# A change to a kernel

A Trainium2 kernel in Tile for eight cores. Each change is traced through the code before it is run; then its result is given, and at the end why.

## The reference

~~~python
import math
import jax, jax.numpy as jnp
from jax import lax
import numpy as np
D_MODEL = 1024
BATCH = 1
SEQ = 256
DEPTH = 2
N_EVEN = (DEPTH + 1) // 2
N_ODD = DEPTH // 2
D_FF = 2816
N_MOD = 9
EPS = 1e-6
ATT_HEADS = 4
ATT_QK_DIM = 64
ATT_V_DIM = 2 * ATT_QK_DIM
QK_COLS = ATT_HEADS * 2 * ATT_QK_DIM
ATT_WIDTH = ATT_HEADS * ATT_V_DIM
Q_BLOCK = 128
POOL_WINDOWS = (2, 4, 8, 16)
POOL_GROUPS = len(POOL_WINDOWS)
POOL_WIDTH = D_MODEL // 2
POOL_GROUP_DIM = POOL_WIDTH // POOL_GROUPS
AB_IN_WIDTH = 2 * QK_COLS + ATT_WIDTH + POOL_WIDTH
MIX_WIDTH = ATT_WIDTH + POOL_WIDTH
CONV_WIDTH = D_MODEL
CONV_K = 3
kernel_name = "hybrid_diffattn_pool_shortconv_macaron_adaln"
def rmsnorm(x, g):
    xf = x.astype(jnp.float32)
    y = xf * lax.rsqrt(jnp.mean(xf * xf, axis=-1, keepdims=True) + EPS)
    return (y * g.astype(jnp.float32)).astype(x.dtype)
def modulated_norm(x, g, shift, scale):
    return rmsnorm(x, g) * (1 + scale) + shift
def swiglu(h, wg, wu, wd):
    return (jax.nn.silu(h @ wg) * (h @ wu)) @ wd
def diff_attention(q1, q2, k1, k2, v, lam):
    b, h, s, _ = q1.shape
    nb = s // Q_BLOCK
    scale = ATT_QK_DIM ** -0.5
    kpos = jnp.arange(s)
    def blocks(q):
        return q.reshape(b, h, nb, Q_BLOCK, q.shape[-1]).transpose(2, 0, 1, 3, 4)
    def one_block(args):
        qa, qb, i = args
        qpos = i * Q_BLOCK + jnp.arange(Q_BLOCK)
        mask = kpos[None, :] <= qpos[:, None]
        def probs(q, k):
            sc = jnp.einsum('bhqd,bhkd->bhqk', q, k).astype(jnp.float32) * scale
            sc = jnp.where(mask, sc, -jnp.inf)
            return jax.nn.softmax(sc, axis=-1)
        w = probs(qa, k1) - lam * probs(qb, k2)
        return jnp.einsum('bhqk,bhkd->bhqd', w.astype(v.dtype), v)
    out = lax.map(one_block, (blocks(q1), blocks(q2), jnp.arange(nb)))
    return out.transpose(1, 2, 0, 3, 4).reshape(b, h, s, v.shape[-1])
def multiscale_pool(u, pool_w, pool_scale):
    b, s, _ = u.shape
    uf = u.astype(jnp.float32).reshape(b, s, POOL_GROUPS, POOL_GROUP_DIM)
    cs = jnp.cumsum(uf, axis=1)
    t = jnp.arange(s)
    outs = []
    for g, w in enumerate(POOL_WINDOWS):
        csg = cs[:, :, g]
        lagged = jnp.pad(csg, ((0, 0), (w, 0), (0, 0)))[:, :s]
        cnt = jnp.minimum(t + 1, w).astype(jnp.float32)[None, :, None]
        outs.append((csg - lagged) / cnt - uf[:, :, g])
    d = jnp.stack(outs, axis=2)
    y = jnp.einsum('bsgc,gcd->bsgd', d, pool_w.astype(jnp.float32))
    y = y.reshape(b, s, POOL_WIDTH) * pool_scale.astype(jnp.float32)
    return y.astype(u.dtype)
def attn_pool_mixer(h, layer_idx, w_in, qk_g, lq1, lk1, lq2, lk2, subln_g, pool_w, pool_scale, w_out):
    b, s, _ = h.shape
    proj = h @ w_in
    q, k, v, u = jnp.split(proj, [QK_COLS, 2 * QK_COLS, 2 * QK_COLS + ATT_WIDTH], axis=-1)
    q = rmsnorm(q.reshape(b, s, ATT_HEADS, 2, ATT_QK_DIM), qk_g[0]).transpose(0, 2, 3, 1, 4)
    k = rmsnorm(k.reshape(b, s, ATT_HEADS, 2, ATT_QK_DIM), qk_g[1]).transpose(0, 2, 3, 1, 4)
    v = v.reshape(b, s, ATT_HEADS, ATT_V_DIM).transpose(0, 2, 1, 3)
    lam_init = 0.8 - 0.6 * math.exp(-0.3 * layer_idx)
    f32 = jnp.float32
    lam = (jnp.exp(jnp.sum(lq1.astype(f32) * lk1.astype(f32)))
           - jnp.exp(jnp.sum(lq2.astype(f32) * lk2.astype(f32))) + lam_init)
    o = diff_attention(q[:, :, 0], q[:, :, 1], k[:, :, 0], k[:, :, 1], v, lam)
    o = rmsnorm(o, subln_g) * (1 - lam_init)
    o = o.transpose(0, 2, 1, 3).reshape(b, s, ATT_WIDTH)
    p = multiscale_pool(u, pool_w, pool_scale)
    return jnp.concatenate([o, p], axis=-1) @ w_out
def short_conv_mixer(h, w_in, conv_w, w_out):
    b_gate, c_gate, xin = jnp.split(h @ w_in, 3, axis=-1)
    v = c_gate * xin
    s = v.shape[1]
    vp = jnp.pad(v, ((0, 0), (CONV_K - 1, 0), (0, 0)))
    y = conv_w[0] * vp[:, 0:s]
    for j in range(1, CONV_K):
        y = y + conv_w[j] * vp[:, j:j + s]
    return (b_gate * y) @ w_out
def setup_float32(seed: int = 0) -> dict:
    key = jax.random.key(0)
    ks = jax.random.split(key, 24)
    f32 = jnp.float32
    def nrm(k, shape, scale):
        return jax.random.normal(k, shape, f32) * scale
    D = D_MODEL
    return {
        "x": nrm(ks[0], (BATCH, SEQ, D), 1.0),
        "c": nrm(ks[1], (BATCH, D), 1.0),
        "norm_g": 1.0 + nrm(ks[2], (DEPTH, 3, D), 0.05),
        "w_ada": nrm(ks[3], (DEPTH, D, N_MOD * D), D ** -0.5),
        "b_ada": nrm(ks[4], (DEPTH, N_MOD * D), 0.02),
        "ffn_wg": nrm(ks[5], (DEPTH, 2, D, D_FF), D ** -0.5),
        "ffn_wu": nrm(ks[6], (DEPTH, 2, D, D_FF), D ** -0.5),
        "ffn_wd": nrm(ks[7], (DEPTH, 2, D_FF, D), D_FF ** -0.5),
        "w_in_ab": nrm(ks[8], (N_EVEN, D, AB_IN_WIDTH), D ** -0.5),
        "qk_norm_g": 1.0 + nrm(ks[9], (N_EVEN, 2, ATT_QK_DIM), 0.05),
        "lambda_q1": nrm(ks[10], (N_EVEN, ATT_QK_DIM), 0.1),
        "lambda_k1": nrm(ks[11], (N_EVEN, ATT_QK_DIM), 0.1),
        "lambda_q2": nrm(ks[12], (N_EVEN, ATT_QK_DIM), 0.1),
        "lambda_k2": nrm(ks[13], (N_EVEN, ATT_QK_DIM), 0.1),
        "subln_g": 1.0 + nrm(ks[14], (N_EVEN, ATT_V_DIM), 0.05),
        "pool_w": nrm(ks[15], (N_EVEN, POOL_GROUPS, POOL_GROUP_DIM, POOL_GROUP_DIM), POOL_GROUP_DIM ** -0.5),
        "pool_scale": 1.0 + nrm(ks[16], (N_EVEN, POOL_WIDTH), 0.1),
        "w_out_ab": nrm(ks[17], (N_EVEN, MIX_WIDTH, D), MIX_WIDTH ** -0.5),
        "w_in_c": nrm(ks[18], (N_ODD, D, 3 * CONV_WIDTH), D ** -0.5),
        "conv_w": nrm(ks[19], (N_ODD, CONV_K, CONV_WIDTH), CONV_K ** -0.5),
        "w_out_c": nrm(ks[20], (N_ODD, CONV_WIDTH, D), CONV_WIDTH ** -0.5),
    }
def reference_float32(x, c, norm_g, w_ada, b_ada, ffn_wg, ffn_wu, ffn_wd, w_in_ab, qk_norm_g,
              lambda_q1, lambda_k1, lambda_q2, lambda_k2, subln_g, pool_w, pool_scale,
              w_out_ab, w_in_c, conv_w, w_out_c):
    b = x.shape[0]
    c_act = jax.nn.silu(c)
    for l in range(DEPTH):
        mod = (c_act @ w_ada[l] + b_ada[l]).reshape(b, N_MOD, 1, D_MODEL)
        sh1, sc1, g1, sh2, sc2, g2, sh3, sc3, g3 = [mod[:, i] for i in range(N_MOD)]
        h = modulated_norm(x, norm_g[l, 0], sh1, sc1)
        x = x + 0.5 * g1 * swiglu(h, ffn_wg[l, 0], ffn_wu[l, 0], ffn_wd[l, 0])
        h = modulated_norm(x, norm_g[l, 1], sh2, sc2)
        if l % 2 == 0:
            e = l // 2
            m = attn_pool_mixer(h, l, w_in_ab[e], qk_norm_g[e], lambda_q1[e], lambda_k1[e],
                                lambda_q2[e], lambda_k2[e], subln_g[e], pool_w[e],
                                pool_scale[e], w_out_ab[e])
        else:
            o = l // 2
            m = short_conv_mixer(h, w_in_c[o], conv_w[o], w_out_c[o])
        x = x + g2 * m
        h = modulated_norm(x, norm_g[l, 2], sh3, sc3)
        x = x + 0.5 * g3 * swiglu(h, ffn_wg[l, 1], ffn_wu[l, 1], ffn_wd[l, 1])
    return x
_drawn_inputs = setup_float32
def setup_float32(seed=0):
    import zlib
    import numpy as np
    out = dict(_drawn_inputs(seed))
    spreads = {}
    factors = {'qk_norm_g': 4.14, 'lambda_q1': 8.0, 'lambda_q2': 3.016, 'subln_g': 2.844}
    for name, (base, spread) in spreads.items():
        noise = np.random.default_rng([zlib.crc32(name.encode()), seed]).standard_normal(out[name].shape)
        drawn = base * np.exp(spread * noise) if base else spread * noise
        out[name] = __import__('jax').numpy.asarray(drawn.astype(out[name].dtype))
    for name, factor in factors.items():
        out[name] = (out[name] * factor).astype(out[name].dtype)
    return out
def setup_inputs():
    return {k: jnp.asarray(v).astype(jnp.bfloat16) for k, v in setup_float32(0).items()}
def reference(**inputs):
    out = reference_float32(**{k: v.astype(jnp.float32) for k, v in inputs.items()})
    return jax.tree.map(lambda v: v.astype(jnp.bfloat16), out)
~~~

## The kernel

This version passes the check below. Parts that the changes do not touch are left out, as marked.

~~~python
import math
import numpy as np
import ml_dtypes
import concourse.bass as bass
from concourse import mybir
BF = mybir.dt.bfloat16
F32 = mybir.dt.float32
ALU = mybir.AluOpType
AF = mybir.ActivationFunctionType
AX = mybir.AxisListType
GROUPS = [list(range(8))]
ALL = ("core_a", "core_b", "hbm")
# ... lines 13 to 48 left out
def kernel(tc, ins, outs):
# ... lines 50 to 54 left out
    with tc.sbuf_pool(name="wt", bufs=1) as W, tc.sbuf_pool(name="sb", bufs=2) as S, \
            tc.psum_pool(name="pu", bufs=3) as PU, tc.psum_pool(name="pd", bufs=1) as PD, \
# ... lines 57 to 81 left out
        def piece(us, out, in_, i=0):
            pieces.append((us, out, in_, i))
# ... lines 84 to 122 left out
        bank, last = [0.0], [None]
        def feed(us, ev=None):
            bank[0] += us
            last[0] = ev
            while pieces and bank[0] > 0.3:
                t, out, in_, _ = pieces.pop(0)
                d = ld(out=out, in_=in_)
                if ev is not None:
                    tc.add_manual_dep(d.ins, ev.ins.name, sync_dep, reason="load pacing")
                bank[0] -= t
        def need(*tiles):
            def waiting():
                return any(p_[1].tensor is t_[:].tensor or p_[1].tensor.name == t_[:].tensor.name
                           for p_ in pieces for t_ in tiles)
            while waiting():
                feed(max(0.0, 0.31 - bank[0]), last[0])
# ... lines 139 to 159 left out
        def start_chain(n, ev=None):
            while len(chain) < n:
# ... lines 162 to 165 left out
                elif ev is not None:
                    tc.add_manual_dep(d.ins, ev.ins.name, sync_dep, reason="load pacing")
                chain.append(d)
# ... lines 169 to 198 left out
        class Exchange:
# ... lines 200 to 202 left out
            def send(self, dst, src, kind, pattern):
                r = self.cc.sems[self.i]
                self.i += 1
                inc = self.cc.remote_dma_broadcast_einops(dst, src, remote_sem=r, **{kind: pattern})
                self.cc.wait_inc(r, inc, acquire=[dst])
                if self.i == len(self.cc.sems):
                    self.cm.__exit__(None, None, None)
        ex = [None]
        def allgather(dst, src):
            ex[0].send(dst, src, "repeat", "R p f -> S p R f")
        def alltoall(dst, src):
            ex[0].send(dst, src, "rearrange", "R p S f -> S p R f")
# ... lines 215 to 217 left out
        spin = PU.tile([128, 512], F32, tag="u", name="spin")
# ... lines 219 to 228 left out
        for hb in range(2):
# ... lines 230 to 259 left out
        def mods_mm(l, i0, i1):
            n = i1 - i0
            while any(p_[1].tensor.name == wa[l][:].tensor.name and p_[3] < i1 for p_ in pieces):
                feed(max(0.0, 0.31 - bank[0]), last[0])
            ps = PM.tile([128, 8, n, 2], F32, tag="m", name="mods")
            for i in range(n):
                for m in range(8):
                    col = (i0 + i) * 1024 + m * 128
                    mm(ps[:, m, i, :], wa[l][:, col:col + 128], chl[:, 8, :], start=True, stop=True)
            return ps
        def mods_pack(ps, dst, n):
            f = S.tile([128, 8, n], F32, tag=f"msum{n}", bufs=1, name="msum")
            V.tensor_reduce(f[:], ps[:], AX.X, ALU.add)
# ... lines 273 to 279 left out
            return [v] + derive(l, i0, i1, tmp[:])
        ST = ("A", "B")
        class Half:
            pass
        nop = lambda: None
        hv = [Half(), Half()]
        for h_ in hv:
            h_.msg, h_.rn, h_.yq, h_.rqs, h_.fq = None, [], [], [], []
        def open_ex(stream, what):
            dsts = []
            for w in what.split():
                if w[0] == "m":
                    dsts.append(mrcv[:])
                    continue
                h = hv["AB".index(w[1])]
                n = w[1]
                if w[0] == "r":
                    h.rn.append((S.tile([128, 8, 136], BF, tag="rcv" + n, name="rcv" + n), 128 + int(w[2:] or 0)))
                    dsts.append(h.rn[-1][0][:, :, 0:h.rn[-1][1]])
                elif w[0] == "q":
                    h.rqs.append(S.tile([128, 8, 64], BF, tag=f"rcvq{len(h.rqs)}", bufs=1, name="rcvq"))
                    dsts.append(h.rqs[-1][:])
                elif w[0] == "g":
                    h.fq.append(S.tile([64, 8, 128], BF, tag=f"finq{len(h.fq)}", bufs=1, name="finq"))
                    dsts.append(h.fq[-1][:])
                elif w[0] == "y":
                    h.yq.append(S.tile([128, 8, 131], BF, tag="y" + n, name="y" + n))
                    dsts.append(h.yq[-1][:])
                else:
                    h.fin = S.tile([128, 8, 128], BF, tag="y" + n, name="fin" + n)
                    dsts.append(h.fin[:])
            ex[0] = Exchange(stream, dsts)
        def y_sq(hb):
            h = hv[hb]
            h.sq = S.tile([128, 128], BF, tag="sq", name="sq")
            A.activation(h.sq[:], x32[:, hb, :], AF.Square)
        def y_msg(hb, l, s, eng):
            h = hv[hb]
            if h.msg is None:
                h.msg = S.tile([128, 131], BF, tag=f"ymsg{hb}", name="ymsg")
            (G if eng is A else V).tensor_copy(h.msg[:, 128:130], shv[l, s][:])
            if eng is A:
                return A.activation(h.msg[:, 0:128], x32[:, hb, :], AF.Copy, scale=avec[l, s][:])
            return V.tensor_scalar(h.msg[:, 0:128], x32[:, hb, :], avec[l, s][:], None, ALU.mult)
        def y_sp(hb):
            h = hv[hb]
            if h.msg is None:
                h.msg = S.tile([128, 131], BF, tag=f"ymsg{hb}", name="ymsg")
            h.sp = PM.tile([128, 1], F32, tag="m", name="sp")
            mm(h.sp[:], h.sq[:], ones[:, 0:1], start=True, stop=True)
        def y_ss(hb):
            h = hv[hb]
            h.ssev = V.tensor_scalar(h.msg[:, 130:131], h.sp[:], 1.0 / 1024, EPS / 8, ALU.mult, ALU.add)
        def y_sum(hb):
            y_sp(hb)
            y_ss(hb)
        def y_send(hb, us=1.4):
            h = hv[hb]
            h.yn = h.yq.pop(0)
            allgather(h.yn[:], h.msg[:])
            h.msg = None
            feed(us, h.ssev)
        def norm(hb):
            h = hv[hb]
            h.y = h.yn
            ss = S.tile([128, 1], F32, tag="ss")
            V.tensor_reduce(ss[:], h.y[:, :, 130], AX.X, ALU.add)
            h.rc = S.tile([128, 1], F32, tag=f"rc{hb}")
            nc.gpsimd.tensor_tensor(h.rc[:], ss[:], negh[:], ALU.pow)
        def norm_bcast(hb):
            h = hv[hb]
            rp = PM.tile([128, 128], F32, tag="m")
            mm(rp[:], h.rc[:].broadcast_to([128, 128]), identf[:], start=True, stop=True)
            h.rb = S.tile([128, 128], F32, tag=f"rb{hb}")
            A.copy(h.rb[:], rp[:])
        def rb2(hb, rows, n):
            return hv[hb].rb[0:rows].rearrange("p (o f) -> p o f", o=1).broadcast_to([rows, n, 128])
        bias_t = {(l, f): W.tile([128, 3, 2], F32, name=f"bu{l}{f}") for l in range(2) for f in range(2)}
        def up_mm(l, f, hb, mt, gi, alone=False, mid=None):
            h = hv[hb]
# ... lines 360 to 366 stand in the diff
            need(w)
            for k in range(8):
                if k == 4 and mid is not None:
                    mid()
                mm(h.ps[mt][0:rows, 0 if alone else gi, 0:n], w[:, k, mt * 128:mt * 128 + rows], h.y[:, k, 0:n],
                   start=k == 0, stop=k == 7)
        def up_t(l, f, hb, mt, gi=None):
            h = hv[hb]
            rows = 128 if mt < 2 else 96
            b = bias_t[l, f]
# ... lines 377 to 383 stand in the diff
                if hb == 0:
                    V.tensor_reduce(b[0:rows, mt, :], ps[0:rows, :, 128:130], AX.X, ALU.add)
                V.tensor_tensor(t[0:rows], ps[0:rows, :, 0:128], rb2(hb, rows, 2), ALU.mult)
                silu()
            else:
                if hb == 0:
                    V.tensor_reduce(b[0:rows, mt, gi:gi + 1], ps[0:rows, 0, 128:130], AX.X, ALU.add)
                V.tensor_tensor(t[0:rows, gi, :], ps[0:rows, 0, 0:128], h.rb[0:rows], ALU.mult)
                if gi == 0:
                    silu()
        def up_act(l, f, hb, mt):
            h = hv[hb]
# ... lines 396 to 409 stand in the diff
                mp = mods_mm(*mods)
# ... lines 411 to 423 stand in the diff
                    late()
                    if mods and not mods_late:
                        mods_pack(mp, snd[:, :, 128:128 + n], n // 2)
            if nxt is not None and nf:
                norm(nxt)
            V.tensor_copy(snd[:, 0:4, 0:128], dn[0][:])
            ev = A.copy(snd[:, 4:8, 0:128], dn[1][:])
            if nxt is not None and not nf:
                norm(nxt)
            def send():
                e = mods_pack(mods_mm(*mods), snd[:, :, 128:128 + n], n // 2) if mods_late else ev
                h.rcv, w_ = h.rn.pop(0)
                assert w_ == 128 + n
                alltoall(h.rcv[:, :, 0:128 + n], snd[:, :, 0:128 + n])
                feed(us, e)
            if mods_late:
                h.send = send
            else:
                send()
        def down_last(l, f, hb):
            h = hv[hb]
            w = wd[l, f]
            need(w)
            dn = [PD.tile([128, 8, 64], F32, tag=f"d{q}", name=f"d{q}") for q in range(2)]
            snd = [S.tile([128, 8, 64], BF, tag=f"sndq{q}", bufs=1, name="sndq") for q in range(2)]
            for k in range(3):
                rows = 128 if k < 2 else 96
                for c in range(2):
                    for m in range(8):
                        mm(dn[c][:, m, :], w[0:rows, k, m * 128:m * 128 + 128], h.act[0:rows, k, c * 64:c * 64 + 64],
                           start=k == 0 and m == 0, stop=k == 2, skip_group_check=True)
                if k == 1:
                    up_t(l, f, hb, 2, 1)
                    up_act(l, f, hb, 2)
            A.copy(snd[0][:], dn[0][:])
            alltoall(h.rqs[0][:], snd[0][:])
            V.tensor_copy(snd[1][:], dn[1][:])
            alltoall(h.rqs[1][:], snd[1][:])
        def final_half0(hb, c, n):
            hv[hb].fps = hv[hb].fps if c else []
            ps = fill("m", 128, n, "fps")[0:64]
            mm(ps, x32[:, hb, c * 64:c * 64 + 64], identf[:], start=True, stop=False)
            hv[hb].fps.append(ps)
        def final_half(hb, c):
            h = hv[hb]
            ps = h.fps[c]
            for r in range(8):
                mm(ps, h.rqs[c][:, r, :], dgl[:], start=False, stop=r == 7)
            msg = S.tile([64, 128], BF, tag=f"fmsg{c}", bufs=1, name="fmsg")
            V.tensor_copy(msg[:], ps)
            allgather(h.fq[c][:], msg[:])
        def out_half(hb, c):
            t0 = hb * 128 + c * 64
            ld(out=outs[0][0, t0:t0 + 64, :], in_=hv[hb].fq[c][:].rearrange("p r f -> p (r f)"))
        def update(l, s, hb, ps):
            V.scalar_tensor_tensor(x32[:, hb, :], ps, gvec[l, s][:], x32[:, hb, :], ALU.mult, ALU.add)
        def reduce(hb):
            h = hv[hb]
            h.ups = PM.tile([128, 512], F32, tag="m", name="rd")
            for r in range(8):
# ... lines 484 to 490 stand in the diff
                norm(hb)
                y_msg(1, 0, 0, V)
                y_send(1, 0)
                opn()
                for mt in range(3):
                    up_mm(l, f, hb, mt, 0)
                norm_bcast(hb)
                hooks[0]()
                for mt in range(3):
                    if mt == 2:
                        up_t(l, f, hb, 2, 0)
                    up_mm(l, f, hb, mt, 1, mt == 2)
                    if mt < 2:
                        up_t(l, f, hb, mt)
                    if mt == 1:
                        up_act(l, f, hb, 0)
                up_act(l, f, hb, 1)
                down(l, f, hb, mods, nxt=nxt, us=us, mods_late=True)
                return
            if red_late:
                up_mm(l, f, hb, 0, 0, mid=hooks[0])
                up_mm(l, f, hb, 0, 1)
# ... lines 513 to 559 stand in the diff
        bv = W.tile([128, 1], F32, name="bv")
        lam1 = W.tile([128, 1], F32, name="lam1")
        lps = W.tile([128, 2], F32, name="lps")
        le = W.tile([128, 2], F32, name="le")
        gg = W.tile([128, 1], F32, name="gg")
        gs = W.tile([128, 1], F32, name="gs")
        def mix_params1():
            p2 = PM.tile([128, 32], BF, tag="m")
            T.transpose(p2[:], pr2[:], ident[0:32, 0:32])
            V.tensor_copy(par[:, 32:64], p2[:])
            pl = S.tile([128, 2], BF, tag="lam", bufs=1)
            lv = par[:, 39:43].rearrange("p (a b) -> p a b", b=2)
            V.tensor_tensor(pl[:], lv[:, :, 0], lv[:, :, 1], ALU.mult)
            V.tensor_tensor(gg[:], par[:, 37:38], par[:, 38:39], ALU.mult)
            V.tensor_scalar(gs[:], par[:, 36:37], 1.0 - LAM_INIT, None, ALU.mult)
            return pl
        def mix_params1b(pl):
            lp = PM.tile([128, 2], F32, tag="m")
            mm(lp[:], ones, pl[:], start=True, stop=True)
            V.tensor_copy(lps[:], lp[:])
        def mix_params2():
            A.preload_act_table_set("natural_log_exp_and_others")
        def mix_params3():
            V.scalar_tensor_tensor(coef[64:128], le[64:128, 1:2], -LAM_INIT, le[64:128, 0:1], ALU.add, ALU.subtract)
            V.tensor_tensor(lam1[:], le[:, 1:2], le[:, 0:1], ALU.subtract)
            V.tensor_scalar(lam1[:], lam1[:], 1.0 - LAM_INIT, None, ALU.add)
        def rs_ln(ss_ps, n, cols, tag):
            lnv = S.tile([128, cols], F32, tag=f"ln{tag}", name="lnv")
            A.activation(lnv[:], ss_ps, AF.Ln, scale=1.0 / n, bias=epst[:])
            return lnv
        def rs_exp(lnv, cols, tag):
            r = S.tile([128, cols], F32, tag=f"rs{tag}", name="rsv")
            A.activation(r[:], lnv[:], AF.Exp, scale=-0.5)
            return r
        def ab_qk(hb, ci, k0=0, k1=8):
            h = hv[hb]
            n = 130 if hb == 0 else 128
            need(wqk, wvu, wpool, tab)
            if ci == 1 and k0 == 0:
                h.qk = PU.tile([128, 2, 132], F32, tag="u", name="qk")
            for k in range(k0, k1):
                mm(h.qk[:, ci, 0:n], wqk[:, k, ci, :], h.y[:, k, 0:n], start=k == 0, stop=k == 7)
        def ab_vu(hb, k0=0, k1=8):
            h = hv[hb]
            if k0 == 0:
                h.vu = PU.tile([128, 256], F32, tag="u", name="vu")
            for k in range(k0, k1):
                mm(h.vu[:], h.y[:, k, 0:128], wvu[:, k].rearrange("p c n -> p (c n)"), start=k == 0, stop=k == 7)
        def ab_bias_mm():
            h = hv[0]
            h.bps = PM.tile([128, 2], F32, tag="m", name="bps")
            for k in range(8):
                mm(h.bps[:], wvu[:, k, 0, :], h.y[:, k, 128:130], start=k == 0, stop=k == 7)
        def ab_bias():
            V.tensor_reduce(bv[:], hv[0].bps[:], AX.X, ALU.add)
            V.tensor_tensor(bv[:], bv[:], lam1[:], ALU.mult)
        def ab_t(hb, us=0):
            h = hv[hb]
            if hb == 0:
                V.tensor_reduce(bqk[:], h.qk[:, :, 128:130], AX.X, ALU.add)
            t = h.qt = S.tile([128, 2, 128], F32, tag="qkt", name="qkt")
            feed(us, V.tensor_tensor(t[:], h.qk[:, :, 0:128], rb2(hb, 128, 2), ALU.mult))
            h.sqk = S.tile([128, 192], BF, tag="sqk", name="sqk")
            h.tq = S.tile([128, 64], F32, tag="tq", name="tq")
            V.tensor_scalar(h.tq[:], t[:, 0, bass.ds(j64, 64)], bqk[:, 0:1], None, ALU.add)
        def ab_t2(hb):
            h = hv[hb]
            A.activation(h.sqk[:, 64:192], h.qt[:, 1, :], AF.Square, bias=bqk[:, 1:2])
            A.activation(h.sqk[:, 0:64], h.tq[:], AF.Square)
        def ab_rs(hb, n):
            h = hv[hb]
            sp = fill("m", 192, n, "spq")
            mm(sp, blk, h.sqk[:], start=True, stop=True)
            h.rq = rs_exp(rs_ln(sp, 64, 192, "qk"), 192, "qk")
        def ab_qkn(hb):
            h = hv[hb]
            h.qh = S.tile([128, 64], F32, tag="qh", name="qh")
            V.scalar_tensor_tensor(kt[:, hb, :], h.qt[:, 1, :], bqk[:, 1:2], h.rq[:, 64:192], ALU.add, ALU.mult)
            V.scalar_tensor_tensor(h.qh[:], h.tq[:], gg[:], h.rq[:, 0:64], ALU.mult, ALU.mult)
        def ab_v(hb):
            h = hv[hb]
            V.tensor_scalar(vt[:, hb].rearrange("p c n -> p (c n)"), h.vu[:], h.rc[:], None, ALU.mult)
        def ab_sc(hb, n=0):
# ... lines 643 to 666 left out
        def ab_pool1(hb, n=0):
# ... lines 668 to 707 left out
        def ab_omsg(hb, us):
# ... lines 709 to 712 left out
            feed(us, ev)
        def ab_out2(hb):
            h = hv[hb]
            need(woab)
            h.ups = PM.tile([128, 512], F32, tag="m", name="rd")
            for k in range(8):
                part, hd = k // 4, k % 4
                mm(h.ups[:, 0:128], woab[:, k, :], h.rcv[:, 2 * hd:2 * hd + 2, part * 64:part * 64 + 64],
# ... lines 721 to 726 left out
        def c_proj(hb, mid=nop):
# ... lines 728 to 731 left out
            for gi, grp in enumerate(((1, 2), (0,))):
                ps = PU.tile([128, 2, 132], F32, tag="u", name="cps")
                h.cps.append(ps)
                for q, ci in enumerate(grp):
                    for k in range(8):
                        if q == 1 and k == 4:
                            norm_bcast(hb)
                        mm(ps[:, q, 0:n], wc[:, k, ci, :], h.y[:, k, 0:n], start=k == 0, stop=k == 7)
                    if q == 0:
                        mid()
                        mid = nop
        def c_t(hb, gi):
            h = hv[hb]
            ps, g0, ng = ((h.cps[0], 1, 2), (h.cps[1], 0, 1))[gi]
            if gi == 0:
                h.ct = S.tile([128, 3, 128], F32, tag="ct", name="ct")
            if hb == 0:
                V.tensor_reduce(bc[:, g0:g0 + ng], ps[:, 0:ng, 128:130], AX.X, ALU.add)
            V.tensor_tensor(h.ct[:, g0:g0 + ng, :], ps[:, 0:ng, 0:128], rb2(hb, 128, ng), ALU.mult)
            if gi == 0:
# ... lines 752 to 754 left out
            h = hv[hb]
            o = 2 + hb * 128
            V.scalar_tensor_tensor(vbuf[:, o:o + 128], h.ct[:, 1, :], bc[:, 1:2], h.xi[:], ALU.add, ALU.mult)
        def c_conv(hb):
            h = hv[hb]
            h.cv = PM.tile([128, 128], F32, tag="m", name="cv")
            o = hb * 128
            for jj in range(3):
                mm(h.cv[:], dcw[:, jj, :], vbuf[:, o + jj:o + jj + 128], start=jj == 0, stop=jj == 2)
        def c_omsg(hb):
            h = hv[hb]
            h.omsg = S.tile([128, 128], BF, tag=f"omsg{hb}", name="omsg")
            ev = V.scalar_tensor_tensor(h.omsg[:], h.ct[:, 0, :], bc[:, 0:1], h.cv[:], ALU.add, ALU.mult)
            h.rcv = h.rn.pop(0)[0]
            allgather(h.rcv[:, :, 0:128], h.omsg[:])
            feed((0, 2.5)[hb], ev)
        def c_out(hb):
            h = hv[hb]
            h.ups = PM.tile([128, 512], F32, tag="m", name="rd")
            if hb == 0:
                warm(h.ups[:], 2)
            for k in range(8):
                need(woc)
                mm(h.ups[:, 0:128], woc[:, k, :], h.rcv[:, k, 0:128], start=k == 0, stop=k == 7)
        dgl = W.tile([128, 128], BF, name="dgl")
        def final(hb, n):
            h = hv[hb]
            ps = fill("m", 128, n, "fps")
            mm(ps, x32[:, hb, :], identf[:], start=True, stop=False)
            for r in range(8):
                mm(ps, h.rcv[:, r, 0:128], dgl[:], start=False, stop=r == 7)
            msg = S.tile([128, 128], BF, tag=f"omsg{hb}")
            V.tensor_copy(msg[:], ps)
            allgather(h.fin[:], msg[:])
        class steps:
            def __init__(self, l, s, hb, mm_=reduce, eng=A, us=1.4):
                nl, ns = (l, s + 1) if s < 2 else (l + 1, 0)
                self.red = lambda: mm_(hb)
                def upd():
                    update(l, s, hb, hv[hb].ups[:, 0:128])
                    y_sq(hb)
                self.upd = upd
                self.ym = lambda: y_msg(hb, nl, ns, eng)
                self.ysum = lambda: y_sum(hb)
                self.ysend = lambda: y_send(hb, us)
            def all(self):
                return self.red, self.upd, self.ym, self.ysum, self.ysend
        def rget(l, i0, i1, hb):
            h = hv[hb]
            return mods_get(l, i0, i1, lambda: h.rcv[:, :, 128:128 + 2 * (i1 - i0)])
        mrcv = S.tile([128, 8, 8], BF, tag="mrcv", bufs=1)
        msnd = S.tile([128, 8, 8], BF, tag="msnd", bufs=1)
        def OE(stream, what):
            return lambda: open_ex(stream, what)
        def fill(tag, cols, n, name):
            t = PM.tile([128, 512], F32, tag=tag, name=name)
            warm(t[:], n)
            return t[:, 0:cols]
        open_ex("P", "yA yB")
        m0 = PU.tile([128, 2, 2], F32, tag="u")
        for hb in range(2):
            y_sq(hb)
        load_pr2()
        warm(spin[:], 2)
        for hb in range(2):
            y_sum(hb)
        T.transpose(pt_ps[:], pr1[:], ident[0:32, 0:32])
        V.tensor_copy(par[:, 0:32], pt_ps[:])
        for i in range(2):
            for t in range(8):
                mm(m0[:, i, :], w0c[:, t, i, :], chl[:, t, :], start=t == 0, stop=t == 7)
            if i == 0:
                warm(spin[:], 2)
        ms0 = S.tile([128, 2], F32, tag="ms0", bufs=1)
        V.tensor_reduce(ms0[:], m0[:], AX.X, ALU.add)
        for v in derive(0, 0, 2, ms0[:]):
            ev = v()
        start_chain(13, ev)
        y_msg(0, 0, 0, V)
        y_send(0, 0)
# ... lines 835 to 849 stand in the diff
        norm_bcast(0)
        ab_qk(0, 0, 4, 8)
        ab_vu(0)
        ab_bias_mm()
        ab_t(0)
        ab_t2(0)
        mix_params3()
        sB = steps(0, 0, 1)
        ab_rs(0, 0)
        sB.red()
        sB.upd()
        sB.ym()
        y_sp(1)
        ab_qkn(0)
        y_ss(1)
        y_send(1, 2.8)
        ab_bias()
        ab_v(0)
        ab_sc(0, 1)
        ab_pool1(0)
        ab_sm(0)
        ab_pool2(0)
        ab_pool3(0)
        ab_cm(0)
        ab_pool4(0)
        hv[1].y = hv[1].yn
        ab_qk(1, 1)
        norm(1)
        ab_wp(0, 0)
        ab_qk(1, 0)
        ab_op(0)
        norm_bcast(1)
        ab_t(1)
        ab_vu(1, 0, 4)
        ab_sp2(0)
        ab_t2(1)
        mp = mods_mm(0, 5, 9)
        ab_vu(1, 4, 8)
        ab_omsg(0, 2.2)
        mods_pack(mp, msnd[:], 4)
        alltoall(mrcv[:], msnd[:])
        ab_rs(1, 0)
        ab_v(1)
        ab_qkn(1)
        gA = mods_get(0, 5, 9, lambda: mrcv[:])
        for v in gA[:3]:
            v()
        sA = steps(0, 1, 0, ab_out2)
        fill("m", 128, 4, "hold")
        sA.red()
        ab_sc(1)
        sA.upd()
        gA[3]()
        sA.ym()
        ab_sm(1)
        ab_pool1(1)
        y_sp(0)
        y_ss(0)
        fill("m", 128, 3, "hold")
        y_send(0, 4.2)
        open_ex("Q", "rB yB")
        ab_pool2(1)
        ab_pool3(1)
        ab_cm(1)
        ab_pool4(1)
        fill("m", 128, 2, "hold")
        norm(0)
        ab_wp(1, 0)
        def h0():
            ab_op(1)
        def h1():
            ab_sp2(1)
            ab_omsg(1, 3.4)
        def h2():
            A.preload_act_table_set("silu_and_others")
        ffn_half(0, 1, 0, *steps(0, 1, 1, ab_out2, us=0.6).all(), OE("P", "rA6 yA"), mods=(1, 0, 3), hooks=(h0, h1, h2), nxt=1, red_late=True, nf=False)
        ffn_half(0, 1, 1, *steps(0, 2, 0).all(), OE("Q", "rB yB"), get=rget(1, 0, 3, 0), nxt=0)
        ffn_half(1, 0, 0, *steps(0, 2, 1).all(), OE("P", "rA4 yA"), mods=(1, 3, 5), nxt=1)
        ffn_half(1, 0, 1, *steps(1, 0, 0).all(), OE("Q", "rB8 rA yB yA"), mods=(1, 5, 9), get=rget(1, 3, 5, 0), nxt=0, us=2.0)
        c_proj(0)
        c_params()
        sB = steps(1, 0, 1)
        gB = rget(1, 5, 9, 1)
# ... lines 933 to 936 left out
        sB.red()
        c_omsg(0)
        sB.upd()
        sB.ym()
        fill("m", 128, 3, "hold")
        sB.ysum()
# ... lines 943 to 946 left out
        sA = steps(1, 1, 0, c_out)
        sA.red()
        sA.upd()
        norm(1)
        sA.ym()
        c_proj(1, lambda: (sA.ysum(), y_send(0, 2.0)))
        open_ex("P", "rB yB")
# ... lines 954 to 960 left out
        ffn_half(1, 1, 0, *steps(1, 1, 1, c_out).all(), OE("Q", "rA qB qB fA gB gB"), nxt=1, hooks=(c1,))
        ffn_half(1, 1, 1, nop, nop, nop, nop, nop, nop, last=True)
# ... lines 963 to 971 left out
~~~

## The check

Each version is built for the chip and then run in the instruction-level simulator with its race detector on. The run must end, and the outputs must be finite and agree with the reference within bounds. A version can fail by a data race, a semaphore race, a deadlock, NaN or inf, wrong values, a read of memory that it has not written, or a refusal by the build. The simulator fills memory that was never written with NaN and refuses most reads of bytes that still belong to an earlier tile. Tile gives a tile its slot at its first write; tiles of one tag take their slots in the order in which the code first writes them, while other ready work may be reordered; a deadlock over slots is found when the kernel is built.

## Change 1, to the kernel above

~~~diff
--- before.py
+++ after.py
@@ -360,7 +360,7 @@
             n = 130 if hb == 0 else 128
             rows = 128 if mt < 2 else 96
             if gi == 0:
-                h.ps[mt] = PU.tile([128, 2, 132], F32, tag="u", name="ups")
+                h.ps[mt] = h.psg[mt] = PU.tile([128, 2, 132], F32, tag="u", name="ups")
             elif alone:
                 h.ps[mt] = PM.tile([128, 2, 132], F32, tag="m", name="ups")
             w = (wg, wu)[gi][l, f]
@@ -377,7 +377,7 @@
             if gi != 1:
                 h.t[mt] = S.tile([128, 2, 128], BF, tag="t", bufs=3, name="t")
                 h.sg[mt] = S.tile([128, 128], BF, tag="sg", bufs=3, name="sg")
-            t, ps = h.t[mt], h.ps[mt]
+            t, ps = h.t[mt], (h.psg if gi == 0 else h.ps)[mt]
             def silu():
                 A.activation(h.sg[mt][0:rows], t[0:rows, 0, :], AF.Silu, bias=b[0:rows, mt, 0:1])
             if gi is None:
@@ -396,14 +396,14 @@
             rows = 128 if mt < 2 else 96
             V.scalar_tensor_tensor(h.act[0:rows, mt, :], h.t[mt][0:rows, 1, :], bias_t[l, f][0:rows, mt, 1:2],
                                    h.sg[mt][0:rows], ALU.add, ALU.mult)
-        def down(l, f, hb, mods=None, ysum=lambda: None, ysend=lambda: None, nxt=None, us=2.8, late=lambda: None, mods_late=False, mp=None, y_late=False, nf=True):
+        def down(l, f, hb, mods=None, ysum=lambda: None, ysend=lambda: None, nxt=None, us=2.8, late=lambda: None, mods_late=False, mp=None, y_at=None, nf=True):
             h = hv[hb]
             w = wd[l, f]
             need(w)
             n = 2 * (mods[2] - mods[1]) if mods else 0
             snd = S.tile([128, 8, 136], BF, tag=f"snd{hb}")
             dn = [PD.tile([128, 4, 128], F32, tag=f"d{q}", name=f"d{q}") for q in range(2)]
-            if not y_late:
+            if y_at is None:
                 ysum()
                 ysend()
             if mods and not mods_late and mp is None:
@@ -411,13 +411,13 @@
             for k in range(3):
                 rows = 128 if k < 2 else 96
                 for m in range(8):
-                    if y_late and k == 1 and m == 4:
+                    if y_at == (k, m):
                         y_sp(1 - hb)
                     mm(dn[m // 4][:, m % 4, :], w[0:rows, k, m * 128:m * 128 + 128], h.act[0:rows, k, :],
                        start=k == 0 and m % 4 == 0, stop=k == 2, skip_group_check=True)
                 if k == 1:
                     up_t(l, f, hb, 2, 1)
-                    if y_late:
+                    if y_at is not None:
                         y_ss(1 - hb)
                         ysend()
                     up_act(l, f, hb, 2)
@@ -484,7 +484,7 @@
                 mm(h.ups[:, 0:128], ident, h.rcv[:, r, 0:128], start=r == 0, stop=r == 7)
         def ffn_half(l, f, hb, red, upd, ym, ysum, ysend, opn, g_first=False, mods=None, get=(), hooks=(), nxt=None, us=2.8, late=lambda: None, red_late=False, nf=True, last=False):
             h = hv[hb]
-            h.ps, h.t, h.sg = [None] * 3, [None] * 3, [None] * 3
+            h.ps, h.psg, h.t, h.sg = [None] * 3, [None] * 3, [None] * 3, [None] * 3
             h.act = S.tile([128, 3, 128], BF, tag=f"act{hb}")
             hooks, get = list(hooks) + [nop] * 4, list(get) + [nop] * 5
             if g_first:
@@ -513,47 +513,61 @@
                 hooks[1]()
                 norm_bcast(hb)
                 hooks[2]()
+                if hb == 1:
+                    up_t(l, f, hb, 0)
                 up_mm(l, f, hb, 1, 0)
                 up_mm(l, f, hb, 1, 1)
-                up_t(l, f, hb, 0)
+                if hb == 0:
+                    up_t(l, f, hb, 0)
+                up_t(l, f, hb, 1)
+                up_act(l, f, hb, 0)
+                up_mm(l, f, hb, 2, 0)
+                up_t(l, f, hb, 2, 0)
+                up_act(l, f, hb, 1)
+                def fold():
+                    for g in get[:3]:
+                        g()
+                    red()
+                up_mm(l, f, hb, 2, 1, True, mid=fold if hb == 1 else None)
+                if hb == 0:
+                    fold()
+                mp = mods_mm(*mods) if mods else None
+                upd()
+                get[3]()
+                ym()
+                down(l, f, hb, mods, ysum, lambda: (ysend(), opn()), nxt, us, late, mp=mp, y_at=(hb, 4 - 4 * hb), nf=nf)
+                return
+            up_mm(l, f, hb, 0, 0)
+            hooks[0]()
+            up_mm(l, f, hb, 0, 1)
+            hooks[1]()
+            norm_bcast(hb)
+            up_t(l, f, hb, 0)
+            up_mm(l, f, hb, 1, 0)
+            up_mm(l, f, hb, 1, 1)
+            if last:
                 up_t(l, f, hb, 1)
                 up_act(l, f, hb, 0)
                 up_mm(l, f, hb, 2, 0)
                 up_t(l, f, hb, 2, 0)
                 up_act(l, f, hb, 1)
                 up_mm(l, f, hb, 2, 1, True)
-                mp = mods_mm(*mods) if mods else None
-                red()
-                upd()
-                ym()
-                down(l, f, hb, mods, ysum, lambda: (ysend(), opn()), nxt, us, late, mp=mp, y_late=True, nf=nf)
+                down_last(l, f, hb)
                 return
-            up_mm(l, f, hb, 0, 0)
-            hooks[0]()
-            up_mm(l, f, hb, 0, 1)
-            hooks[1]()
-            norm_bcast(hb)
-            hooks[3]()
-            up_t(l, f, hb, 0)
-            up_mm(l, f, hb, 1, 0)
-            hooks[2]()
-            up_mm(l, f, hb, 1, 1)
             for g in get[:3]:
                 g()
             red()
             up_t(l, f, hb, 1)
+            upd()
             get[3]()
-            upd()
             up_act(l, f, hb, 0)
-            up_act(l, f, hb, 1)
             ym()
             up_mm(l, f, hb, 2, 0)
+            up_mm(l, f, hb, 2, 1, True, mid=lambda: y_sp(1 - hb))
+            y_ss(1 - hb)
+            up_act(l, f, hb, 1)
             up_t(l, f, hb, 2, 0)
-            up_mm(l, f, hb, 2, 1, True)
-            if last:
-                down_last(l, f, hb)
-                return
-            down(l, f, hb, mods, ysum, lambda: (ysend(), opn()), nxt, us, late, nf=nf)
+            down(l, f, hb, mods, nop, lambda: (ysend(), opn()), nxt, us, late, nf=nf)
         kt = W.tile([128, 2, 128], F32, name="kt")
         vt = W.tile([128, 2, 2, 128], BF, name="vt")
         bqk = W.tile([128, 2], F32, name="bqk")
@@ -835,15 +849,12 @@
         def h00():
             A.activation(cf[:, 8:9], ccol[:], AF.Silu)
             split((chl[:, 8:9, 0], chl[:, 8:9, 1]), cf[:, 8:9])
+            mix_params1b(mix_params1())
+        def h01():
+            hv[0].send()
         warm(spin[:], 12)
         ffn_half(0, 0, 0, nop, nop, nop, nop, nop, OE("Q", "rA6 yA"), g_first=True, mods=(0, 2, 5), nxt=1, us=2.9, hooks=(h00,))
-        pl_ = []
-        def h01():
-            hv[0].send()
-            pl_.append(mix_params1())
-        def h02():
-            mix_params1b(pl_[0])
-        ffn_half(0, 0, 1, *steps(0, 0, 0, us=1.6).all(), OE("P", "rB yB rA m yA"), get=rget(0, 2, 5, 0), nxt=0, us=2.8, hooks=(h01, nop, h02), late=mix_params2)
+        ffn_half(0, 0, 1, *steps(0, 0, 0, us=1.6).all(), OE("P", "rB yB rA m yA"), get=rget(0, 2, 5, 0), nxt=0, us=2.8, hooks=(nop, h01), late=mix_params2, red_late=True)
         A.activation(le[:], lps[:], AF.Exp)
         ab_qk(0, 1)
         ab_qk(0, 0, 0, 4)
~~~

### Trace

1. Hunks, in order.
 - `up_mm`: the gate tile (PU tag `u`) is also stored as `h.psg[mt]`.
 - `up_t`: `gi == 0` reads `h.psg`, any other value reads `h.ps`.
 - `down`: `y_late` becomes `y_at`, a (k, m) pair that places `y_sp(1 - hb)` (PM tag `m`). `y_ss` and `ysend` stay after k 1.
 - `ffn_half` head: `h.psg` is initialised.
 - `ffn_half` body: the `red_late` branch gains an hb 1 form with `fold`. The plain branch moves `upd` before `get[3]`, puts `y_sp` inside `up_mm(2, 1)`, and puts `up_t(2, 0)` after that matmul. `last` leaves early. `hooks[2]` and `hooks[3]` go from the plain branch.
 - Startup: the `mix_params1` pair moves into `h00`, `h01` becomes hook 1, `h02` goes, and call (0,0,1) gets `red_late=True`.

2. Does any `up_t` read the wrong PSUM tile? In the plain branch `up_mm(l, f, hb, 2, 0)` sets `h.ps[2]` and `h.psg[2]` to the PU tile. Then `up_mm(..., 2, 1, True, ...)` replaces `h.ps[2]` by the PM tile. The later `up_t(2, 0)` reads `h.psg[2]`, plane 0: columns 0:128, and 128:130 when hb is 0, both written since n is 130. In `down`, `up_t(2, 1)` reads `h.ps[2]`, the PM tile, whose plane 0 is written because of `0 if alone else gi`. For mt 0 and 1 `gi` is None and `h.ps` holds the PU tile with both planes. In the `g_first` path `up_t(2, 0)` runs before the alone matmul, and `h.psg[2]` is the same tile. The names hold on every path.

3. Call (0,0,1), hb 1, `red_late`, by hand. `hooks` is `(nop, h01)` plus nops. `up_mm(0, 0, mid=nop)` and `up_mm(0, 1)` read `hv[1].y`, set by `norm(1)` in the previous `down` (`nxt=1`, `nf` True). `h01` runs `hv[0].send()`, which `down` of call (0,0,0) stored under `mods_late`. It sets `hv[0].rcv` and does the `alltoall`. `norm_bcast(1)` follows and writes `h.rb` before `up_t(0)`. Then come mt 1, the mt 2 gate, and `up_mm(2, 1, True, mid=fold)`: k 0 to 3, the fold, k 4 to 7. Inside `fold`, `reduce(0)` reads `hv[0].rcv`, already sent, and `get[:3]` reads the same buffer. The receive precedes its readers.

4. Does the order of sends still match the exchange? `OE("Q", "rA6 yA")` is opened in call (0,0,0). Its sends are the alltoall in `h01`, then `y_send(0)` in `down` after k 1. `opn` then opens `"rB yB rA m yA"`, and the closing `send()` takes rB first. In the plain branch `ysend(), opn()` runs at the head of `down` because `y_at` is None, then the rX alltoall. For (0,1,0), Q holds rB (`h1`, `ab_omsg(1)`) then yB. All agree with the lists.

5. Does `fold` or a `mid` break an accumulation? `start=k == 0` falls in the PM tile of `up_mm`. The inserted `reduce` or `y_sp` writes another tile, and PSUM tiles are padded to a bank. The Trainium skill's PSUM page says that `first_mm` clears bits only in the bank holding its output, over the quadrants written. The open group in the alone bank keeps its bits. The same holds for `y_sp` between `dn` matmuls at (0, 4) or (1, 0).

6. Slots of tag `m`. The count of PM buffers is left out. PU has 3 and PD has two one-buffer tags, so at most three of eight banks remain. Call (0,1,0), hb 0: alone tile, `rd`, `mods`, then `sp` at (0, 4). `upd` reads `rd` and frees it before `sp` is written. The alone tile lives to `up_t(2, 1)` and `mods` to `mods_pack`. The peak is three live, as before, when the order was alone, mods, rd, sp at (1, 4). Call (0,0,1) has alone, `rd`, `sp` and no mods of its own; the one in `h01` comes before alone. In the plain branch: `rd`, alone, `sp`, then `mods` in `down`. `y_ss` reads `sp` without needing `mods`, and `upd` has freed `rd`. No tile waits on a later tile's reader.

7. Cross-engine cycle in the plain branch? TensorE at k 4 of `up_mm(2, 1)` waits for `h.sq`, from `y_sq` in `upd`, which waits on `reduce`. That matmul was issued earlier. VectorE then holds `up_act(0)`, the `ym` work and `y_ss`, and `y_ss` waits for `sp`. `up_mm(2, 0)` ahead of it needs the third PU slot, released by the previous half's `up_t(2, 0)`, not by anything behind `y_ss`. `up_t(2, 0)` after `y_ss` reads a finished PU tile. Tag `t` has three buffers for mt 0, 1, 2, and the previous half's last `t` is released by its `up_act(2)`. The chain moves forward.

8. Is `y_ss` given its `h.msg`? `ym()` writes it before `y_sp` in both branches, and `y_send` reads columns 0:131 after `y_ss` writes 130:131. In the plain branch `ysum` is passed as `nop`, so `y_sp` and `y_ss` run once each. In `red_late` `ysum` is passed but `y_at` is not None, so again one time.

9. `upd` now precedes `get[3]`. Could `get[3]` write `gvec`? `derive` is left out. The main code gives evidence: for `gA = mods_get(0, 5, 9, ...)` it runs `gA[:3]`, `sA.upd()`, then `gA[3]()`, then `sA.ym()`, so the gate of index 5 is written within the first three. Indices 2 to 5 start with the same kind, the gate `gvec[0, 0]` that `update(0, 0, 0)` needs. For (0,1,1) the gate is `gvec[0, 2]` and for (1,0,1) `gvec[1, 0]`; neither lies in that call's own range, so both come from earlier gets. `get[3]` still precedes `ym`. The printed lines support the order without proving it.

10. The move of `mix_params1` into `h00`. It reads `pr2`, whose `load_pr2()` stands before the first `y_sum`; its body is left out. With `mix_params1b` it writes `par[:, 32:64]`, `gg`, `gs` and `lps`, all declared above. `p2` and `lp` take tag `m` in turn, each with one reader right after. `le` reads `lps` later, and `mix_params3` comes after that. `mods_mm(0, 2, 5)` in `h01` needs `chl[:, 8]`, split in `h00`. The act table preload in `late` comes after the last `Silu` of the half.

11. Dropped hooks: the plain calls pass at most `(c1,)`, which is `hooks[0]`. The `last` call passes nops, so skipping `red`, `upd` and `ym` loses nothing; `up_t(1)`, `up_act(0)`, `up_t(2, 0)` and `up_act(1)` are there before `down_last`, which does `up_t(2, 1)` and `up_act(2)`. Every weight read still goes through `need(w)`, so moved `feed` points cannot leave a load unissued.

12. Weighing: no fault is followed to an end. The riskiest new access is `up_t(2, 0)` after the alone tile replaced `h.ps[2]`, closed by `(h.psg if gi == 0 else h.ps)[mt]`. What remains open is the hidden order in `derive` and the PM count. The forecast is a pass.

Verdict before the run: it passes the check (chance of passing: 85 in 100).

### Result

The version passed the check.

## Why change 1 passed

A near version gave wrong values:

~~~text
AssertionError: relative error 3.314516e-01 > 2e-2
assert 0.33145162192921573 < 0.02
~~~

From that version to this one:

~~~diff
--- before.py
+++ after.py
@@ -361,5 +361,5 @@
             rows = 128 if mt < 2 else 96
             if gi == 0:
-                h.ps[mt] = PU.tile([128, 2, 132], F32, tag="u", name="ups")
+                h.ps[mt] = h.psg[mt] = PU.tile([128, 2, 132], F32, tag="u", name="ups")
             elif alone:
                 h.ps[mt] = PM.tile([128, 2, 132], F32, tag="m", name="ups")
@@ -378,5 +378,5 @@
                 h.t[mt] = S.tile([128, 2, 128], BF, tag="t", bufs=3, name="t")
                 h.sg[mt] = S.tile([128, 128], BF, tag="sg", bufs=3, name="sg")
-            t, ps = h.t[mt], h.ps[mt]
+            t, ps = h.t[mt], (h.psg if gi == 0 else h.ps)[mt]
             def silu():
                 A.activation(h.sg[mt][0:rows], t[0:rows, 0, :], AF.Silu, bias=b[0:rows, mt, 0:1])
@@ -485,5 +485,5 @@
         def ffn_half(l, f, hb, red, upd, ym, ysum, ysend, opn, g_first=False, mods=None, get=(), hooks=(), nxt=None, us=2.8, late=lambda: None, red_late=False, nf=True, last=False):
             h = hv[hb]
-            h.ps, h.t, h.sg = [None] * 3, [None] * 3, [None] * 3
+            h.ps, h.psg, h.t, h.sg = [None] * 3, [None] * 3, [None] * 3, [None] * 3
             h.act = S.tile([128, 3, 128], BF, tag=f"act{hb}")
             hooks, get = list(hooks) + [nop] * 4, list(get) + [nop] * 5
~~~

The place where this change could most easily break is the plain branch of `ffn_half`. It now runs `up_mm(l, f, hb, 2, 1, True, mid=lambda: y_sp(1 - hb))` before `up_t(l, f, hb, 2, 0)`. With `alone` set, `up_mm` executes `h.ps[mt] = PM.tile(...)`, so from then on `h.ps[2]` names the up projection's PSUM tile. The gate half would be read after its name has moved.

What keeps it right is the pair `h.ps[mt] = h.psg[mt] = PU.tile(...)` and `(h.psg if gi == 0 else h.ps)[mt]`: the gate tile keeps its own name until `up_t(2, 0)` has read it, and `up_t(2, 1)` in `down` still finds the PM tile.

The near version differs only in lacking `psg`. There, in the plain branch, `up_t` with `gi == 0` took `h.ps[2]`, the up product, so both the SiLU input and, for `hb == 0`, the gate bias column came from the up weights. Both tiles keep plane 0 of the same shape and both are written, so nothing is unwritten, unordered or refused. The run ended with finite values and `relative error 3.314516e-01 > 2e-2`. The rule comes from the code: a Python attribute names the tile last bound to it when the instruction is traced.

On a chip. No chip run of this version is shown, and a pass in the simulator leaves that open.

The trace in hindsight. The forecast was right, and step 2 decided it: it followed `h.ps[2]` through its rebinding and closed the risk with `h.psg`. Step 7 has a false reason: "`up_mm(2, 0)` ahead of it needs the third PU slot, released by the previous half's `up_t(2, 0)`". Each half makes three gate tiles on three slots, so that is true where a plain half directly follows another half, but before the plain half (1,1,0) `c_proj` puts tiles on the same tag. The same step is false in saying that VectorE holds "the `ym` work": every plain call builds `steps` with the default `eng=A`, so `y_msg` runs `G.tensor_copy` and `A.activation`, and none of it on `V`. Step 11's "Every weight read still goes through `need(w)`" is also too wide, since `mods_mm` reads `wa[l]` behind its own `feed` loop; that loop serves the same end, so its conclusion stands. The pass settles the slot doubt of step 6, which rested on an unprinted PM count, and the order of `get[3]` in step 9, inferred from the `gA` lines because `derive` is left out.

To carry over. When a consumer is moved past a call that rebinds the attribute it reads its tile through, check which tile that name holds at the consumer's new place.
